# A change to a kernel

A Trainium2 kernel in raw Bass. Each change is traced through the code before it is run; then its result is given, and at the end why.

## The inputs

From the reference program:

~~~python
D_MODEL = 1024
BATCH = 1
SEQ = 256
DEPTH = 2
GRID_W = 64
CTX_LEN = 256
HEAD_DIM = 64
BLOCK = 128
WINDOW = 128
ROPE_BASE = 10000.0
NORM_EPS = 1e-6
NEG_INF = -1e30
N_BRANCH = 4
BRANCH_WIDTH = 256
RW_HEADS = 4
RW_WIDTH = RW_HEADS * HEAD_DIM
RW_DECAY_LORA = 64
RW_AAA_LORA = 64
RW_MV_LORA = 32
RW_GATE_LORA = 128
RW_GN_EPS = 64e-5
SW_HEADS = 4
SW_KV_HEADS = 2
MLA_HEADS = 4
MLA_NOPE = 64
MLA_ROPE = 32
MLA_V = 64
MLA_Q_RANK = 256
MLA_KV_RANK = 128
GA_HEADS = 4
GA_KV_HEADS = 2
D_FF = 3584
N_EXPERTS = 8
TOP_K = 2
D_FF_EXPERT = 3584
MOE_BLOCK = 128
IN_WIDTHS = (4 * RW_WIDTH,
             SW_HEADS * HEAD_DIM, SW_KV_HEADS * HEAD_DIM, SW_KV_HEADS * HEAD_DIM,
             MLA_Q_RANK, MLA_KV_RANK, MLA_ROPE,
             GA_HEADS * HEAD_DIM, GA_KV_HEADS * HEAD_DIM, GA_KV_HEADS * HEAD_DIM,
             N_BRANCH * D_MODEL)
kernel_name = 'hybrid_flow_backbone'
~~~

The reference program's inputs, by name, type and shape:

~~~text
x: float32 [1, 256, 1024]
c: float32 [1, 1024]
ctx: float32 [1, 256, 1024]
c_ctx: float32 [1024]
w_mod: float32 [2, 1024, 6144]
b_mod: float32 [2, 6144]
norm1: float32 [2, 1024]
norm2: float32 [2, 1024]
w_in: float32 [2, 1024, 6560]
w_branch: float32 [2, 4, 256, 1024]
w_out: float32 [2, 1024, 1024]
rw_mu: float32 [2, 2, 1024]
rw_w0: float32 [2, 2, 256]
rw_w1: float32 [2, 2, 256, 64]
rw_w2: float32 [2, 2, 64, 256]
rw_a0: float32 [2, 2, 256]
rw_a1: float32 [2, 2, 256, 64]
rw_a2: float32 [2, 2, 64, 256]
rw_v0: float32 [1, 256]
rw_v1: float32 [1, 256, 32]
rw_v2: float32 [1, 32, 256]
rw_g1: float32 [2, 256, 128]
rw_g2: float32 [2, 128, 256]
rw_k_k: float32 [2, 256]
rw_k_a: float32 [2, 256]
rw_r_k: float32 [2, 256]
rw_ln_w: float32 [2, 256]
rw_ln_b: float32 [2, 256]
sw_sink: float32 [2, 4]
mla_q_norm: float32 [2, 256]
mla_w_uq: float32 [2, 256, 384]
mla_kv_norm: float32 [2, 128]
mla_w_ukv: float32 [2, 128, 512]
ga_q_norm: float32 [2, 64]
ga_k_norm: float32 [2, 64]
ffn_w1: float32 [1, 1024, 3584]
ffn_w3: float32 [1, 1024, 3584]
ffn_w2: float32 [1, 3584, 1024]
moe_router: float32 [1, 1024, 8]
moe_w1: float32 [1, 8, 1024, 3584]
moe_w3: float32 [1, 8, 1024, 3584]
moe_w2: float32 [1, 8, 3584, 1024]
final_norm: float32 [1024]
~~~

## The kernel

This version passes the check below. Parts that the changes do not touch are left out, as marked.

~~~python
import numpy as np
import concourse.bass as bass
from concourse import mybir
from contextlib import ExitStack
P = 128
D = 1024
KD = D // P
CTX = 256
LAT = 256
TOK = CTX + LAT
DEPTH = 2
UW = 2048
UC = UW // KD
RING = 4
MOE_RING = 7
HALF = UW // 2
CH = 128
NCH = TOK // CH
HD = 64
EXPERTS = 8
FF = 3584
FT = FF // P
PAIRS = FF // UC
SLOTS = 128
MOE_UNITS = 3 * PAIRS
# ... lines 26 to 31 stand in the diff
UNSPLIT = [2] + list(range(7, 2 * PAIRS, 4)) + [33, 38]
SPLIT = [q for q in range(MOE_UNITS) if q not in UNSPLIT]
MOD_UNITS = 6 * D // UC
# ... lines 35 to 54 left out
CN = {}
# ... lines 56 to 60 left out
    CN[_name] = _n
# ... lines 62 to 109 left out
QC, KC, VC, PTB = 20, 24, 28, 34
# ... lines 111 to 113 left out
ROWS = 43
# ... lines 115 to 124 left out
        rows, cols = key
        return self.ap[rows, cols.start - CTX:cols.stop - CTX]
class Book:
# ... lines 128 to 130 left out
    def tick(self, sem, *step):
        by = 1 + self.left_out.pop(sem.name, 0)
        self.count[sem.name] = self.count.get(sem.name, 0) + by
        self.marks[step] = (sem.name, self.count[sem.name])
        return sem, by
    def leave_out(self, sem):
        self.left_out[sem.name] = self.left_out.get(sem.name, 0) + 1
    def same(self, step, other):
        self.marks[other] = self.marks[step]
    def again(self, sem):
        self.count[sem.name] = 0
    def reached(self, sem):
        return self.count.get(sem.name, 0)
def backbone(nc, wstream, small, vecs, consts, router, xin, out, known):
# ... lines 145 to 147 left out
    with ctx:
        def sb(name, shape, dt=F32):
            return ctx.enter_context(nc.sbuf_tensor(name, shape, dt))
        def sem(name):
            return ctx.enter_context(nc.semaphore(name))
        ring = sb("ring", [P, RING, UW])
        high_at = nc.sbuf_base
        ring_at = high_at - 4 * RING * UW
        sb("weights_high_room", [P, 4, HALF])
        xT = sb("xT", [P, KD, TOK])
        hT_at = nc.sbuf_base
# ... lines 159 to 167 stand in the diff
        gain = sb("gain", [P, DEPTH, 2, KD, 2])
        mu0 = sb("mu0", [P, KD])
        omka = sb("omka", [P, 2])
        half = sb("half", [P, 2, 2, NCH])
# ... lines 172 to 181 left out
        rs = sb("rs", [P, 4])
        token_root = sb("token_root", [P, 4])
        bank = [ctx.enter_context(nc.psum_tensor(f"bank{i}", [P, TOK], F32)) for i in range(8)]
        unit_loaded = [sem(f"unit_loaded{i}") for i in range(RING)]
        moe_loaded = [sem(f"moe_loaded{i}") for i in range(MOE_RING)]
        unit_used = sem("unit_used")
        x_loaded, vec_loaded, const_loaded = sem("x_loaded"), sem("vec_loaded"), sem("const_loaded")
        small_loaded, router_loaded, out_stored = sem("small_loaded"), sem("router_loaded"), sem("out_stored")
        norm_mods_loaded = sem("norm_mods_loaded")
        early_mod_loaded = [sem(f"early_mod_loaded{i}") for i in range(EARLY_MODS - EARLY_RING)]
        products = sem("products")
        vectors = sem("vectors")
        scalars = sem("scalars")
        pooled = sem("pooled")
        tick = book.tick
        by_name = {s.name: s for s in (unit_used, products, vectors, scalars, pooled)}
        def done(*step):
            name, value = book.known.get(step, ("products", 1))
            return by_name[name], value
        def T(i, n=1):
            return arena[:, i, :] if n == 1 else arena[:, i:i + n, :]
        def V(name, i=0, n=1):
            return vec[:, VEC[name] + i:VEC[name] + i + n]
        def C(name, n=128, at=0):
            return cn[:, CN[name] + at:CN[name] + at + n]
        def S(name, at=0, n=128):
# ... lines 208 to 276 left out
        picked = sb("picked", [P, 2, 8])
# ... lines 278 to 280 left out
        pass_rank, pass_gate = sb("pass_rank", [P, 2, PASSES + 1]), sb("pass_gate", [P, 2, PASSES + 1])
        ftm = T(0, 4).rearrange("p a b -> p (a b)").rearrange("p (t d) -> p t d", t=2)
        acc = T(4, 4).rearrange("p a b -> p (a b)").rearrange("p (k t) -> p k t", k=KD)
        def part(name, shape, at):
            return nc.alloc_sbuf_tensor_at(name, shape, F32R, offset=at)
# ... lines 286 to 289 left out
        more = T(25, 12).rearrange("p a b -> p (a b)").rearrange("p (s w) -> p s w", s=MOE_RING - RING)
# ... lines 291 to 296 left out
                   "gates": (split_tiles("h_high_gates", 8), h_low),
# ... lines 298 to 316 left out
        def high_turn(q, wide):
            return split_units(wide).index(q)
# ... lines 319 to 333 left out
        def order_room(name, shape, at, dt=F32):
# ... lines 335 to 338 left out
        count8, place8, room8, more8, until8, since8, left8 = (
# ... lines 340 to 344 left out
        halves_of = (T(10)[0:SMALL, :], T(11)[0:SMALL, :])
        gact = T(12).rearrange("p (a f) -> p a f", a=2)
        ghid = T(13).rearrange("p (a f) -> p a f", a=2)
        ys = part("y_rows_high", [P, D], tile_at(21))
        yl = part("y_rows_low", [P, D], tile_at(41))
# ... lines 350 to 355 stand in the diff
        by_name.update({s.name: s for s in (e_products, e_scalars, e_vectors, moe_used)})
        def per_pass(s):
            return MOE_UNITS if s is moe_used else book.known.get(("pass", s.name), 1)
        def in_pass(i, *step):
            name, value = book.known.get(step, ("e_products", 1))
# ... lines 361 to 379 left out
        def _(sp):
# ... lines 381 to 389 left out
            for u in range(RING, DENSE_UNITS):
                if u in norm_mods_at:
                    part_, room_free = norm_mods_at[u]
# ... lines 393 to 447 left out
        def _(pe):
            def mm(o, lhsT, rhs, first=True, last=True):
                return nc.tensor.matmul(o, lhsT, rhs, start=first, stop=last)
# ... lines 451 to 457 left out
            half = [0]
# ... lines 459 to 464 left out
            def half_done(ins, j, *step):
                u, _ = half_at(j)
                ins.then_inc(*tick(unit_used if j % 2 else products, *step))
                book.same(step, ("used", j))
            def project(o, w, stage, l, cols, width=P):
                high, low = h_parts[stage]
                for k in range(KD):
                    pe.wait_ge(*done("h low", stage, l, k))
                    left = (w[0][:, k * P:k * P + width], w[1][:, k * P:k * P + width])
# ... lines 474 to 532 left out
                    ins = nc.tensor.matmul(bank[b][:, 2 * t:2 * t + 2], T(NSQ[tag[0]] + k)[:, at:at + P], C("ones", 2),
                                           start=first and t == 0, stop=last, skip_group_check=True)
# ... lines 535 to 860 left out
            def attention_in(l):
                outs, own_cols, lat = attention_products(l), slice(lo(l), TOK), slice(CTX, TOK)
                def product(n):
                    j, *w = next_half()
                    _, _, cols = outs[n]
# ... lines 866 to 979 left out
            def attention(l):
                pairs, mods = pairs_of(l), ATTENTION_MODS[l]
                def scores(n):
                    br, q, nk, _, hs = pairs[n]
# ... lines 984 to 993 left out
                    for a in range(0, nk, LAT):
                        masked = band and a == CTX
                        for s, h in enumerate(hs):
                            if br == 1:
                                left, right = T(QC + h)[0:96, q:q + P], T(KC + h)[0:96, a:a + LAT]
                            else:
                                tq, tk = ((SWQ, SWK), None, (GAQ, GAK))[br]
                                half_rows = slice(HD * (h // 2), HD * (h // 2) + HD)
                                left, right = T(tq + h % 2)[half_rows, q:q + P], T(tk)[half_rows, a:a + LAT]
# ... lines 1003 to 1008 left out
                def head(n):
                    br, q, nk, _, hs = pairs[n]
# ... lines 1011 to 1065 left out
            def merge(l):
                cols = slice(lo(l), TOK)
                last = len(pairs_of(l)) - 1
# ... lines 1069 to 1132 left out
            def dense_ffn(l):
# ... lines 1134 to 1150 left out
                last = range(FT - 3, FT)
# ... lines 1152 to 1192 left out
            def turn_tokens(half):
                for k in range(4):
                    pe.wait_ge(*done("h", 1, 2, 4 * half + k))
                for t, at in token_blocks(slice(CTX, TOK)):
# ... lines 1197 to 1200 left out
                    ins.then_inc(*tick(products, "tokens turned", i))
# ... lines 1202 to 1205 left out
            nc.tensor.matmul(bank[6][:, 8:16], C("ones"), picked[:, 0, :], start=False, stop=True, skip_group_check=True)
            mm(bank[6][:, 16:24], C("ones"), picked[:, 0, :], True, False)
            mm(bank[6][:, 16:24], C("ones"), picked[:, 1, :], False, True).then_inc(*tick(products, "ranks"))
            turn_tokens(0)
            turn_tokens(1)
            def gather_tokens(b, slots):
                for k in range(4):
                    for t in range(2):
# ... lines 1214 to 1234 stand in the diff
                        for o, left, cols, first, last in factors:
                            ins = mm(o, left[0].bitcast(F32), moe_slot(q)[0][:, cols], first, last)
                        return ins.then_inc(*tick(moe_used, kind, "spent", q))
                    high = moe_high(high_turn(q, wide))
                    pe.wait_ge(*(here("high", q) if split_here(q, wide) else before("next high", high_turn(q, wide))))
                    if not wide:
                        for o, left, cols, first, _ in factors:
                            mm(o, left[0], high[:, cols], first, False)
                        pe.wait_ge(*low_done)
                        for o, left, cols, _, last in factors:
                            ins = mm(o, left[0], low[:, cols], False, last)
                        return ins.then_inc(*tick(moe_used, kind, "spent", q))
# ... lines 1247 to 1255 stand in the diff
                def turn_hidden(p):
                    pe.wait_ge(*here("hidden", p))
                    if p >= 2:
                        pe.wait_ge(*here("hidden low", p - 2))
                    for c in range(2):
                        ins = nc.tensor.transpose(bank[5 - 3 * (p % 2)][:, c * P:(c + 1) * P],
                                                  ghid[:, p % 2, c * P:(c + 1) * P], C("ident"))
                    ins.then_inc(*tick(e_products, kind, "hidden turned", p))
                def scatter_last(g):
                    if g < 2:
                        pe.wait_ge(*before("y kept", g))
# ... lines 1267 to 1278 stand in the diff
                            else:
                                pe.wait_ge(half_added, small_turn(i) + (p - 1))
                        by_unit(q, [(bank[3 + p % 2][:], (xh[:, 4 * b + k, :], xl[:, 4 * b + k, :]),
                                     slice(k * TOK, (k + 1) * TOK), b == 0 and k == 0, b == 1 and k == 3)
# ... lines 1283 to 1293 stand in the diff
                    if p == 3:
                        for g in range(2, 4):
                            scatter_last(g)
                    if p == 5:
                        pe.wait_ge(*here("gates picked"))
                        pe.wait_ge(*here("added", 2))
                        for t in range(2):
                            mm(bank[0][:, LAT:LAT + 2], pm[:, 1, t, :], C("ones", 2), t == 0, t == 1)
# ... lines 1302 to 1323 stand in the diff
                    pe.wait_ge(*done("square", ("final",), k))
                    ins = token_sums(("final",), slice(CTX, TOK), 2, k, k == 0, k == KD - 1)
                if KD - 1 in some:
                    ins.then_inc(*tick(products, "mean square", ("final",)))
            pe.sem_inc(e_products, per_pass(e_products))
            pe.sem_inc(moe_used, MOE_UNITS)
            pe.wait_ge(*done("first picked"))
            for b in range(2):
                for t in range(2):
                    pe.wait_ge(*done("tokens kept", 2 * t + b))
                gather_tokens(b, SMALL).then_inc(*tick(products, "first gathered", b))
# ... lines 1335 to 1343 left out
            for g in range(4):
                if g >= 2:
                    pe.wait_ge(*done("last added", g - 2))
                else:
                    pe.wait_ge(*in_pass(again + (EXPERTS - 1), "y kept", g))
                    pe.wait_ge(*in_pass(again + (EXPERTS - 1), "gathered low", g))
# ... lines 1350 to 1355 left out
        def _(act):
            act.dma_start(cn[:, 0:FIRST_CN], consts[:, 0:FIRST_CN]).then_inc(const_loaded, 16)
            def f(o, i, func, **kw):
                return nc.scalar.activation(o, i, func, **kw)
# ... lines 1360 to 1388 left out
            def h_high(stage, l, k, cols):
                high, _ = h_parts[stage]
# ... lines 1391 to 1462 left out
            for l in range(DEPTH):
# ... lines 1464 to 1558 left out
                def across(n):
                    _, second = ends(groups[n][0])
# ... lines 1561 to 1565 left out
                def across_second(n):
                    first, _ = ends(groups[n][0])
                    copy(FW[first, 1], by_head(3, 0, first), ("W", "W product"), n)
                def solve(n):
                    _, second = ends(groups[n][0])
# ... lines 1571 to 1682 left out
                scale = [HD ** -0.5, 96 ** -0.5, HD ** -0.5]
# ... lines 1684 to 1696 left out
                def turned(n):
# ... lines 1698 to 1753 left out
                if l == 0:
                    weights_high(at + FFN_AT + 4)
                    def hidden_high(k):
                        act.wait_ge(*done("hidden", l, k))
                        f(hid_high[:, k % 4, :], T(k), ACT.Copy).then_inc(*tick(scalars, "hidden high", l, k))
                    for t in range(FT):
                        act.wait_ge(*done("w1", l, t))
                        if t >= 2:
                            act.wait_ge(*done("hidden", l, t - 2))
                        f(T(28 + t % 2), bank[t % 4][:], ACT.Silu).then_inc(*tick(scalars, "silu", l, t))
# ... lines 1764 to 1771 left out
            for i in (0, 2, 1, 3):
                act.wait_ge(*done("tokens turned", i))
                f(ftm[:, i // 2, i % 2 * 512:i % 2 * 512 + 512], bank[TURN_BANK[i]][:], ACT.Copy)\
                    .then_inc(*tick(scalars, "tokens kept", i))
            first_high(AHEAD - 1)
            def expert_pass(i, wide_next=False):
# ... lines 1778 to 1783 stand in the diff
                def before(*step):
                    return in_pass(i - 1, *step)
                def keep(o, src, after, *name):
                    act.wait_ge(*here(*after))
                    f(o, src, ACT.Copy).then_inc(*tick(e_scalars, kind, *name))
                def high(q):
# ... lines 1790 to 1794 left out
                    f(moe_high(high_turn(q, wide)), moe_slot(q)[0], ACT.Copy).then_inc(*tick(e_scalars, kind, "high", q))
                def next_high(q):
# ... lines 1797 to 1799 left out
                    f(moe_high(q), moe_slot(u)[0], ACT.Copy).then_inc(*tick(e_scalars, kind, "next high", q))
# ... lines 1801 to 1804 left out
                def gate(p):
                    act.wait_ge(*here("spent", 2 * p + 1))
                    if p >= 2:
                        act.wait_ge(*here("hidden", p - 2))
                    f(gact[:, p % 2, :], bank[3 + p % 2][:, 0:UC], ACT.Silu).then_inc(*tick(e_scalars, kind, "silu", p))
                def second_half(p):
                    act.wait_ge(*here("spent", 2 * p + 1))
                    if p >= 2:
                        act.wait_ge(*here("hidden", p - 2))
                    f(halves_of[p % 2], bank[3 + p % 2][SMALL:SLOTS, :], ACT.Copy).then_inc(half_out, 1)
# ... lines 1815 to 1825 stand in the diff
                        second_half(p)
# ... lines 1827 to 1848 stand in the diff
                        act.wait_ge(*here("spent", MOE_UNITS - 1))
# ... lines 1850 to 1855 stand in the diff
                pass_end(e_scalars, kind)
            for b in range(2):
                act.wait_ge(*done("first gathered", b))
                f(xh[:, 4 * b:4 * b + 4, 0:SMALL], bank[b][:, 0:4 * SMALL].rearrange("p (k t) -> p k t", k=4), ACT.Copy)\
                    .then_inc(*tick(scalars, "first kept", b))
# ... lines 1861 to 1875 left out
        def _(dve):
# ... lines 1877 to 1882 left out
            def chain(ins):
                fresh[0] += 1
                ins.then_inc(*tick(vectors, "chain", fresh[0]))
                own()
# ... lines 1887 to 1917 left out
                    ins = vx.tensor_tensor_scan(scan8[:, t, :], C("ones", 8), pick[:, t, :], 0.0, ALU.mult, ALU.add)
# ... lines 1919 to 1986 left out
            def scale_x(tag, cols, l=None, stage=None):
# ... lines 1988 to 1995 left out
                scale = bank[{"n1": 3, "n2": 4}[tag[0]]]
# ... lines 1997 to 2095 left out
                    ins = vx.tensor_tensor_scan(s[:, cc], C("ones"), w[:, cc], 0.0, ALU.mult, ALU.add)
# ... lines 2097 to 2135 left out
            def carry_across(l, m):
                _, second = ends(groups[m][0])
# ... lines 2138 to 2194 left out
            def mask_r(l, n):
                up, _ = ways(groups[n][0])
# ... lines 2197 to 2201 left out
            def mask_k(l, n, p):
                up, _ = ways(groups[n][0])
# ... lines 2204 to 2313 left out
            def attention(l):
                pairs = pairs_of(l)
                scale = [HD ** -0.5, 96 ** -0.5, HD ** -0.5]
# ... lines 2317 to 2433 left out
            for l in range(DEPTH):
# ... lines 2435 to 2451 left out
                if l == 0:
                    at = LAYER_START[l]
                    weights_low(at + FFN_AT + 4)
                    def hidden_low(k):
                        dve.wait_ge(*done("hidden high", l, k))
                        step(vx.tensor_tensor(hid_low[:, k, :], T(k), hid_high[:, k % 4, :].bitcast(F32), ALU.subtract),
                             "hidden low", l, k)
                    for t in range(FT):
                        if t % 2 == 0:
                            weights_low(at + FFN_AT + 2 * t + 6)
                        dve.wait_ge(*done("silu", l, t))
                        dve.wait_ge(*done("w3", l, t))
                        step(vx.tensor_tensor(T(t), T(28 + t % 2), bank[4 + t % 4][:], ALU.mult), "hidden", l, t)
# ... lines 2465 to 2471 left out
                    for t in range(KD):
                        dve.wait_ge(*done("down product", l, t))
                        residual(l, 2, t, bank[t])
# ... lines 2475 to 2480 stand in the diff
            def pick_tokens(e, wide):
                for t in range(2):
                    for at, numbers in slot_parts(wide):
                        ins = vx.tensor_scalar(pm[:, 0, t, at], numbers, pass_rank[:, t, bass.ds(e, 1)], None,
# ... lines 2485 to 2495 left out
            for b in range(2):
                dve.wait_ge(*done("first kept", b))
# ... lines 2498 to 2517 left out
            def order_experts():
                vx.memset(over_f[:], 0.0)
                chain(vx.scalar_tensor_tensor(left8[:], count8[:], 8.0, C("lane8", 8), ALU.mult, ALU.subtract))
                chain(vx.tensor_scalar(left8[:, 0:1], left8[:, 0:1], 16.0 * TOK, None, ALU.add))
                chain(vx.tensor_tensor(over8[:], by_rows_of(left8[:], 8), by_columns_of(left8[:], 8), ALU.is_gt))
                chain(vx.reduce_sum(place8[:], over8[:], AX.X))
# ... lines 2524 to 2529 stand in the diff
                    chain(vx.scalar_tensor_tensor(more8[:], left8[:], n * SMALL + 0.5, more8[:], ALU.is_gt, ALU.add))
            def turns():
                chain(vx.tensor_tensor_scan(until8[:], C("ones", 8), more8[:], 0.0, ALU.mult, ALU.add))
                chain(vx.tensor_tensor(since8[:], until8[:], more8[:], ALU.subtract))
# ... lines 2534 to 2538 left out
                chain(vx.tensor_tensor(chosen[:, 0:n, :], by_rows_of(place8[:], n), by_columns_of(C("iota", n, 1), n),
                                       ALU.is_equal))
                chain(vx.tensor_tensor(chosen[:, n:n + m, :], by_rows_of(until8[:], m), by_columns_of(C("iota", m), m),
                                       ALU.is_gt))
                chain(vx.tensor_tensor(chosen_of[:, n:n + m, :], by_rows_of(since8[:], m), by_columns_of(C("iota", m), m),
                                       ALU.is_le))
# ... lines 2545 to 2553 left out
                chain(vx.scalar_tensor_tensor(shift_of[:], C("iota", m), float(SMALL), shift_of[:], ALU.mult, ALU.add))
# ... lines 2555 to 2565 left out
            def pick_gates(i):
                for t in range(2):
                    for at, numbers in slot_parts(not is_small(i)):
                        ins = vx.tensor_scalar(pm[:, 1, t, at], numbers, pass_rank[:, t, bass.ds(i, 1)],
                                               pass_gate[:, t, bass.ds(i, 1)], ALU.is_equal, ALU.mult)
                return ins
# ... lines 2572 to 2577 stand in the diff
                def here(*step):
                    return in_pass(i, kind, *step)
                def before(*step):
                    return in_pass(i - 1, *step)
                def low(q):
# ... lines 2583 to 2586 left out
                    rest(q, high_turn(q, wide)).then_inc(*tick(e_vectors, kind, "low", q))
                def add_last(g):
                    dve.wait_ge(*here("scattered", g))
                    add_rows(g).then_inc(*tick(e_vectors, kind, "added", g))
                def hidden_low(p):
                    dve.wait_ge(*here("hidden kept", p))
                    to = slice(0, SLOTS if wide else SMALL)
                    rest_of = gl[:, 2 * p:2 * p + 2, :] if wide else gh[:, 2 * p:2 * p + 2, SMALL:SLOTS]
                    vx.tensor_tensor(rest_of, bank[5 - 3 * (p % 2)][:, 0:LAT].rearrange("p (k t) -> p k t", k=2)[:, :, to],
                                     gh[:, 2 * p:2 * p + 2, to].bitcast(F32), ALU.subtract)\
                        .then_inc(*tick(e_vectors, kind, "hidden low", p))
                def hidden(p):
                    dve.wait_ge(*here("silu", p))
                    if p >= 2:
                        dve.wait_ge(*here("hidden turned", p - 2))
                    vx.tensor_tensor(ghid[:, p % 2, :], gact[:, p % 2, :], bank[3 + p % 2][:, UC:2 * UC], ALU.mult)\
                        .then_inc(*tick(e_vectors, kind, "hidden", p))
# ... lines 2604 to 2607 left out
                def small_hidden(p):
                    dve.wait_ge(*here("silu", p))
                    if p >= 2:
# ... lines 2611 to 2617 stand in the diff
                rest(head, AHEAD - 1).then_inc(*tick(e_vectors, kind, "low", head))
                for p in range(PAIRS):
# ... lines 2620 to 2625 stand in the diff
                        add_half(p)
                    low(2 * p + AHEAD + 1)
                    if not wide:
# ... lines 2629 to 2644 stand in the diff
                    rest_of = xl[:, 4 * b:4 * b + 4, :] if wide_next else xh[:, 4 * b:4 * b + 4, SMALL:SLOTS]
# ... lines 2646 to 2655 stand in the diff
                for n in range(2):
                    dve.wait_ge(*here("y high", n))
                    half_of = slice(n * 512, (n + 1) * 512)
# ... lines 2659 to 2664 stand in the diff
            for i in range(BIG_PASSES[-1] + 1):
                expert_pass(i, i + 1 in BIG_PASSES)
            with dve.Fori(BIG_PASSES[-1] + 1, EXPERTS) as i:
# ... lines 2668 to 2672 left out
            for g in range(4):
                dve.wait_ge(*done("last scattered", g))
# ... lines 2675 to 2685 left out
def layouts(x, ctx, c, c_ctx, w_mod, b_mod, norm1, norm2, w_in, w_branch, w_out, rw_mu, rw_w0, rw_w1, rw_w2,
# ... lines 2687 to 2691 left out
    def put(tiles):
        nonlocal n
        k, _, w = tiles.shape
# ... lines 2695 to 2718 left out
    def merge(l):
        gates = w_in[l].reshape(KD, P, -1)[:, :, 2464:]
# ... lines 2721 to 2750 left out
        wide = e[i, :2 * PAIRS].reshape(PAIRS, 2, P, KD // 2, 2, UC)
# ... lines 2752 to 2790 left out
    tokens = np.concatenate([ctx[0], x[0]], 0)
# ... lines 2792 to 2826 left out
    put("sin64", np.tile(np.sin(a), (4, 1)))
# ... lines 2828 to 2838 left out
    put("iota", np.tile(np.arange(256.0), (P, 1)))
# ... lines 2840 to 2850 left out
    for _ in range(2):
# ... lines 2852 to 2859 left out
~~~

## The check

Each version is built for the chip and then run in the instruction-level simulator with its race detector on. The run must end, and the outputs must be finite and agree with the reference within bounds. A version can fail by a data race, a semaphore race, a deadlock, NaN or inf, wrong values, a read of memory that it has not written, or a refusal by the build. The simulator fills memory that was never written with NaN and refuses most reads of bytes that still belong to an earlier tile.

## Change 1, to the kernel above

~~~diff
--- before.py
+++ after.py
@@ -26,6 +26,7 @@
 AHEAD = 3
 SMALL = SLOTS // 2
 BIG_PASSES = (1, 2)
+LARGEST = BIG_PASSES[0]
 LAST_TURN = 2
 AGAIN = 5
 PASSES = EXPERTS + AGAIN
@@ -159,9 +160,11 @@
         hT = sb("hT", [P, KD, TOK])
         arena_at = nc.sbuf_base
         arena = sb("arena", [P, NT, TOK])
+        vfirst_at = nc.sbuf_base
         vfirst = sb("vfirst", [P, 2, TOK])
         sm = sb("sm", [P, NSM])
         vec = sb("vec", [P, NVEC])
+        cn_at = nc.sbuf_base
         cn = sb("cn", [P, NCN])
         csil = sb("csil", [P, KD, 32])
         modT = sb("modT", [P, DEPTH, 48, 2])
@@ -350,6 +353,18 @@
         slot_gate = rs[:, 0:1]
         pm = T(23).rearrange("p (g t s) -> p g t s", g=2, t=2)
         ptg = part("slot_rows", [P, LAT], tile_at(24))
+        past_layers, past_tables = vfirst_at, (cn_at + 4 * CN["sin64"] + 31) // 32 * 32
+        gh2 = part("more_hidden", [P, FT, SLOTS], past_layers)
+        ptg2 = part("more_slot_rows", [P, LAT], past_layers + 4 * FT * SLOTS)
+        ghid2 = nc.alloc_sbuf_tensor_at("more_ghid", [P, UC], F32, offset=past_layers + 4 * (FT * SLOTS + LAT))
+        x2 = part("more_tokens", [P, KD, SLOTS], past_tables)
+        ys2 = part("more_rows_high", [P, D], past_tables)
+        halves2 = nc.alloc_sbuf_tensor_at("more_halves", [P, 2, UW // KD * 2], F32, offset=past_tables + 4 * D)
+        yl2 = part("more_rows_low", [P, D], past_tables + 4 * D)
+        slot_gate2 = rs[:, 1:2]
+        pm2 = T(ROWS).rearrange("p (g t s) -> p g t s", g=2, t=2)
+        more_products, more_scalars, more_vectors = sem("more_products"), sem("more_scalars"), sem("more_vectors")
+        by_name.update({s.name: s for s in (more_products, more_scalars, more_vectors)})
         e_products, e_scalars, e_vectors = sem("e_products"), sem("e_scalars"), sem("e_vectors")
         moe_used = sem("moe_used")
         half_out, half_added = sem("half_out"), sem("half_added")
@@ -1214,21 +1229,38 @@
                         ins = mm(bank[b][:, k * slots:(k + 1) * slots], ftm[:, t, (4 * b + k) * P:(4 * b + k + 1) * P],
                                  pm[:, 0, t, 0:slots], t == 0, t == 1)
                 return ins
-            def scatter_rows(g):
+            def gather_more():
+                for k in range(KD):
+                    for t in range(2):
+                        ins = mm(bank[3][:, k * SMALL:(k + 1) * SMALL], ftm[:, t, k * P:(k + 1) * P], pm2[:, 0, t, 0:SMALL],
+                                 t == 0, t == 1)
+                ins.then_inc(*tick(more_products, "more gathered"))
+            def turn_more(p):
+                pe.wait_ge(*done("more hidden", p))
+                if p >= 2:
+                    pe.wait_ge(*done("more hidden low", p - 2))
+                for c in range(2):
+                    ins = nc.tensor.transpose(bank[5 - 3 * (p % 2)][:, LAT + c * P:LAT + (c + 1) * P],
+                                              ghid2[:, c * P:(c + 1) * P], C("ident"))
+                ins.then_inc(*tick(more_products, "more turned", p))
+            def scatter_rows(g, more=False):
+                parts = [(ys, ptg), (yl, ptg)] + ([(ys2, ptg2), (yl2, ptg2)] if more else [])
                 for c in range(2):
                     cols = slice((2 * g + c) * P, (2 * g + c + 1) * P)
-                    mm(bank[g % 2][:, c * LAT:(c + 1) * LAT], ys[:, cols], ptg[:, :], True, False)
-                    ins = mm(bank[g % 2][:, c * LAT:(c + 1) * LAT], yl[:, cols], ptg[:, :], False, True)
+                    for n, (y, rows_at) in enumerate(parts):
+                        ins = mm(bank[g % 2][:, c * LAT:(c + 1) * LAT], y[:, cols], rows_at[:, :], n == 0,
+                                 n == len(parts) - 1)
                 return ins
             def expert_pass(i, wide_next=False):
                 wide = not is_small(i)
                 kind = "wide" if wide else "small"
                 slots_next = SLOTS if wide_next else SMALL
+                full = isinstance(i, int) and i == LARGEST
                 def here(*step):
                     return in_pass(i, kind, *step)
                 def before(*step):
                     return in_pass(i - 1, *step)
-                def by_unit(q, factors, low_done):
+                def by_unit(q, factors, low_done, more=(), more_room=()):
                     low = moe_slot(q)[1]
                     if not wide and q in UNSPLIT:
                         pe.wait_ge(moe_loaded[q % MOE_RING], i * (16 * MOE_UNITS // MOE_RING) + 16 * (q // MOE_RING + 1))
@@ -1247,9 +1279,15 @@
                     for o, left, cols, first, _ in factors:
                         mm(o, left[0], high[:, cols], first, False)
                         mm(o, left[1], high[:, cols], False, False)
+                    for room_free in more_room:
+                        pe.wait_ge(*room_free)
+                    for o, left, cols, first, _ in more:
+                        mm(o, left, high[:, cols], first, False)
                     pe.wait_ge(*low_done)
                     for o, left, cols, _, last in factors:
                         ins = mm(o, left[0], low[:, cols], False, last)
+                    for o, left, cols, _, last in more:
+                        ins = mm(o, left, low[:, cols], False, last)
                     return ins.then_inc(*tick(moe_used, kind, "spent", q))
                 book.again(moe_used)
                 book.again(e_products)
@@ -1267,12 +1305,16 @@
                         pe.wait_ge(*before("gathered low", g))
                     else:
                         pe.wait_ge(*here("added", g - 2))
-                    scatter_rows(g).then_inc(*tick(e_products, kind, "scattered", g))
+                    if isinstance(i, int) and i == LARGEST + 1:
+                        pe.wait_ge(*done("more y kept", 1))
+                    scatter_rows(g, isinstance(i, int) and i == LARGEST + 1).then_inc(*tick(e_products, kind, "scattered", g))
                 for p in range(PAIRS):
                     for b in range(2):
                         q = 2 * p + b
                         if q == 0:
                             pe.wait_ge(*before("gathered low", 1))
+                            if full:
+                                pe.wait_ge(*done("more tokens low"))
                         if b == 0 and p >= 2:
                             if wide:
                                 pe.wait_ge(*here("hidden", p - 2))
@@ -1283,11 +1325,16 @@
                                     for k in range(4)],
                                 None if not wide and q in UNSPLIT else
                                 here("low", q) if high_turn(q, wide) >= AHEAD - 1 else
-                                before("next low", high_turn(q, wide)))
+                                before("next low", high_turn(q, wide)),
+                                [(bank[6 + p % 2][:], x2[:, 4 * b + k, :], slice(k * TOK, (k + 1) * TOK),
+                                  b == 0 and k == 0, b == 1 and k == 3) for k in range(4)] if full else (),
+                                () if not full or b else [done("more half added", p - 2) if p >= 2 else before("y kept", p)])
                         if not wide and b == 0 and p >= 2:
                             turn_hidden(p - 2)
                     if wide and p or p == PAIRS - 1:
                         turn_hidden(p - 1)
+                    if full and p:
+                        turn_more(p - 1)
                     if p == 1:
                         for g in range(2):
                             scatter_last(g)
@@ -1302,22 +1349,45 @@
                         for t in range(2):
                             ins = nc.tensor.transpose(bank[0][:, t * P:(t + 1) * P], pm[:, 0, t, :], C("ident"))
                         ins.then_inc(*tick(e_products, kind, "gates turned"))
+                        if full:
+                            pe.wait_ge(*done("more gates picked"))
+                            pe.wait_ge(*here("added", 3))
+                            for t in range(2):
+                                mm(bank[1][:, LAT:LAT + 2], pm2[:, 1, t, :], C("ones", 2), t == 0, t == 1)
+                            for t in range(2):
+                                ins = nc.tensor.transpose(bank[1][:, t * P:(t + 1) * P], pm2[:, 0, t, :], C("ident"))
+                            ins.then_inc(*tick(more_products, "more gates turned"))
                 pe.wait_ge(*here("tokens picked"))
                 for b in range(2):
                     pe.wait_ge(*(here("added", 3) if b else here("gates kept")))
+                    if full and b:
+                        pe.wait_ge(*done("more gates kept"))
                     gather_tokens(b, slots_next).then_inc(*tick(e_products, kind, "gathered", b))
+                if isinstance(i, int) and i + 1 == LARGEST:
+                    pe.wait_ge(*done("more tokens picked"))
+                    gather_more()
                 for q in range(PAIRS):
                     if q == 0:
                         pe.wait_ge(*here("hidden low", PAIRS - 5))
+                        if full:
+                            pe.wait_ge(*done("more hidden low", PAIRS - 5))
                     if q >= PAIRS - 4:
                         pe.wait_ge(*here("hidden low", q))
+                        if full:
+                            pe.wait_ge(*done("more hidden low", q))
                     by_unit(2 * PAIRS + q,
                             [(bank[6 + n][:], (gh[:, 2 * q + c, :], gl[:, 2 * q + c, :]),
                               slice(c * D + n * 512, c * D + n * 512 + 512), q == 0 and c == 0, q == PAIRS - 1 and c == 1)
                              for c in range(2) for n in range(2)],
-                            None if not wide and 2 * PAIRS + q in UNSPLIT else here("low", 2 * PAIRS + q))
+                            None if not wide and 2 * PAIRS + q in UNSPLIT else here("low", 2 * PAIRS + q),
+                            [(bank[n][:], gh2[:, 2 * q + c, :],
+                              slice(c * D + n * 512, c * D + n * 512 + 512), q == 0 and c == 0, q == PAIRS - 1 and c == 1)
+                             for c in range(2) for n in range(2)] if full else (),
+                            [here("gathered low", b) for b in range(2)] if full and q == 0 else ())
                     if q == LAST_TURN:
                         turn_hidden(PAIRS - 1)
+                        if full:
+                            turn_more(PAIRS - 1)
                 pass_end(e_products, kind)
             def final_sums(some):
                 for k in some:
@@ -1778,6 +1848,7 @@
                 wide = not is_small(i)
                 kind = "wide" if wide else "small"
                 to = slice(0, SLOTS if wide else SMALL)
+                full = isinstance(i, int) and i == LARGEST
                 book.again(e_scalars)
                 def here(*step):
                     return in_pass(i, kind, *step)
@@ -1815,11 +1886,27 @@
                 def small_gate(p):
                     act.wait_ge(half_added, small_turn(i) + (p + 1))
                     f(gact[to, p % 2, :], halves_of[p % 2][:, 0:UC], ACT.Silu).then_inc(*tick(e_scalars, kind, "silu", p))
+                def more_half(p):
+                    if p >= 2:
+                        act.wait_ge(*done("more hidden", p - 2))
+                    f(halves2[0:SMALL, p % 2, :], bank[6 + p % 2][SMALL:SLOTS, :], ACT.Copy)\
+                        .then_inc(*tick(more_scalars, "more half out", p))
+                def more_gate(p):
+                    act.wait_ge(*done("more half added", p))
+                    f(halves2[0:SMALL, p % 2, 0:UC], halves2[0:SMALL, p % 2, 0:UC], ACT.Silu)\
+                        .then_inc(*tick(more_scalars, "more silu", p))
+                def keep_more(p):
+                    act.wait_ge(*done("more turned", p))
+                    f(gh2[:, 2 * p:2 * p + 2, 0:SMALL],
+                      bank[5 - 3 * (p % 2)][:, LAT:TOK].rearrange("p (k t) -> p k t", k=2)[:, :, 0:SMALL], ACT.Copy)\
+                        .then_inc(*tick(more_scalars, "more hidden kept", p))
                 f(es[:, 2:3], V("eps"), ACT.Silu)
                 for p in range(PAIRS):
                     high(2 * p + AHEAD)
                     if wide:
                         gate(p)
+                        if full:
+                            more_half(p)
                     else:
                         if p >= 2:
                             keep_hidden(p - 2)
@@ -1827,22 +1914,36 @@
                     high(2 * p + AHEAD + 1)
                     if not wide:
                         small_gate(p)
+                    if full:
+                        more_gate(p)
                     if wide and p or p == PAIRS - 1:
                         keep_hidden(p - 1)
+                    if full and p:
+                        keep_more(p - 1)
                     if p == 5:
                         act.wait_ge(*here("gates turned"))
                         f(slot_gate, bank[0][:, LAT:LAT + 1], ACT.Copy)
                         keep(ptg[:, :], bank[0][:, 0:LAT], ("gates turned",), "gates kept")
+                        if full:
+                            act.wait_ge(*done("more gates turned"))
+                            f(slot_gate2, bank[1][:, LAT:LAT + 1], ACT.Copy)
+                            f(ptg2[:, :], bank[1][:, 0:LAT], ACT.Copy).then_inc(*tick(more_scalars, "more gates kept"))
                 for b in range(2):
                     slots_next = SLOTS if wide_next else SMALL
                     act.wait_ge(*here("spent", 2 * PAIRS - 1))
                     keep(xh[:, 4 * b:4 * b + 4, 0:slots_next],
                          bank[b][:, 0:4 * slots_next].rearrange("p (k t) -> p k t", k=4), ("gathered", b),
                          "gathered kept", b)
+                if isinstance(i, int) and i + 1 == LARGEST:
+                    act.wait_ge(*done("more gathered"))
+                    f(x2[:, :, 0:SMALL], bank[3][:].rearrange("p (k t) -> p k t", k=KD), ACT.Copy)\
+                        .then_inc(*tick(more_scalars, "more tokens kept"))
                 for q in range(2 * PAIRS + AHEAD, MOE_UNITS):
                     high(q)
                     if q == 2 * PAIRS + AHEAD + LAST_TURN:
                         keep_hidden(PAIRS - 1)
+                        if full:
+                            keep_more(PAIRS - 1)
                 for q in range(AHEAD):
                     if q == AHEAD - 1:
                         act.wait_ge(*here("gates kept"))
@@ -1850,6 +1951,10 @@
                         for n in range(2):
                             f(ys[:, n * 512:(n + 1) * 512], bank[6 + n][:], ACT.Copy, scale=slot_gate)\
                                 .then_inc(*tick(e_scalars, kind, "y high", n))
+                        if full:
+                            for n in range(2):
+                                f(ys2[:, n * 512:(n + 1) * 512], bank[n][:], ACT.Copy, scale=slot_gate2)\
+                                    .then_inc(*tick(more_scalars, "more y high", n))
                     next_high(q)
                 act.wait_ge(*here("next high", AHEAD - 1))
                 f(es[:, 3:4], V("eps"), ACT.Copy)
@@ -2475,6 +2580,19 @@
                         if t >= 2:
                             add_square(("n1", 1), t - 1, slice(0, TOK))
                     weights_low(LAYER_START[1] + 2)
+            def pick_more():
+                for t in range(2):
+                    for at in (0, SMALL):
+                        ins = vx.tensor_scalar(pm2[:, 0, t, at:at + SMALL], C("iota", SMALL, SLOTS),
+                                               pass_rank[:, t, LARGEST:LARGEST + 1], None, ALU.is_equal)
+                return ins
+            def pick_more_gates():
+                for t in range(2):
+                    for at in (0, SMALL):
+                        ins = vx.tensor_scalar(pm2[:, 1, t, at:at + SMALL], C("iota", SMALL, SLOTS),
+                                               pass_rank[:, t, LARGEST:LARGEST + 1], pass_gate[:, t, LARGEST:LARGEST + 1],
+                                               ALU.is_equal, ALU.mult)
+                return ins
             def slot_parts(wide):
                 return [(slice(0, SLOTS), C("iota", SLOTS))] if wide else \
                     [(slice(a, a + SMALL), C("iota", SMALL)) for a in (0, SMALL)]
@@ -2524,6 +2642,8 @@
             def rooms():
                 chain(vx.tensor_scalar(room8[:], place8[:], BIG_PASSES[0] - 0.5, float(SLOTS - SMALL), ALU.is_gt, ALU.mult))
                 chain(vx.scalar_tensor_tensor(room8[:], place8[:], BIG_PASSES[-1] + 0.5, room8[:], ALU.is_lt, ALU.mult))
+                chain(vx.tensor_scalar(more8[:], place8[:], float(LARGEST), float(SMALL), ALU.is_equal, ALU.mult))
+                chain(vx.tensor_tensor(room8[:], room8[:], more8[:], ALU.add))
                 chain(vx.tensor_tensor(left8[:], count8[:], room8[:], ALU.subtract))
                 chain(vx.tensor_scalar(more8[:], left8[:], SMALL + 0.5, None, ALU.is_gt))
                 for n in (2, 3):
@@ -2572,6 +2692,7 @@
             def expert_pass(i, wide_next=False):
                 wide = not is_small(i)
                 first = isinstance(i, int) and i == 0
+                full = isinstance(i, int) and i == LARGEST
                 kind = "wide" if wide else "small"
                 slots_next = SLOTS if wide_next else SMALL
                 book.again(e_vectors)
@@ -2611,7 +2732,25 @@
                         dve.wait_ge(*here("hidden turned", p - 2))
                     vx.tensor_tensor(ghid[0:SMALL, p % 2, :], gact[0:SMALL, p % 2, :], halves_of[p % 2][:, UC:2 * UC],
                                      ALU.mult).then_inc(*tick(e_vectors, kind, "hidden", p))
+                def add_more(p):
+                    dve.wait_ge(*done("more half out", p))
+                    vx.tensor_tensor(halves2[0:SMALL, p % 2, :], halves2[0:SMALL, p % 2, :], bank[6 + p % 2][0:SMALL, :],
+                                     ALU.add).then_inc(*tick(more_vectors, "more half added", p))
+                def more_hidden(p):
+                    dve.wait_ge(*done("more silu", p))
+                    if p:
+                        dve.wait_ge(*done("more turned", p - 1))
+                    vx.tensor_tensor(ghid2[0:SMALL, :], halves2[0:SMALL, p % 2, 0:UC], halves2[0:SMALL, p % 2, UC:2 * UC],
+                                     ALU.mult).then_inc(*tick(more_vectors, "more hidden", p))
+                def more_hidden_low(p):
+                    dve.wait_ge(*done("more hidden kept", p))
+                    vx.tensor_tensor(gh2[:, 2 * p:2 * p + 2, SMALL:SLOTS],
+                                     bank[5 - 3 * (p % 2)][:, LAT:TOK].rearrange("p (k t) -> p k t", k=2)[:, :, 0:SMALL],
+                                     gh2[:, 2 * p:2 * p + 2, 0:SMALL].bitcast(F32), ALU.subtract)\
+                        .then_inc(*tick(more_vectors, "more hidden low", p))
                 dve.wait_ge(*before("next high", AHEAD - 1))
+                if full:
+                    vx.memset(ghid2[SMALL:SLOTS, :], 0.0)
                 if not wide:
                     vx.memset(ghid[SMALL:SLOTS, :, :], 0.0)
                 head = split_units(wide)[AHEAD - 1]
@@ -2620,6 +2759,8 @@
                     low(2 * p + AHEAD)
                     if wide:
                         hidden(p)
+                        if full:
+                            add_more(p)
                     else:
                         if p >= 2:
                             hidden_low(p - 2)
@@ -2629,16 +2770,24 @@
                         small_hidden(p)
                     if wide and p or p == PAIRS - 1:
                         hidden_low(p - 1)
+                    if full:
+                        if p:
+                            more_hidden_low(p - 1)
+                        more_hidden(p)
                     if p in (1, 3):
                         add_last(p - 1)
                         add_last(p)
                     if p == 2:
                         pick_gates(i).then_inc(*tick(e_vectors, kind, "gates picked"))
+                        if full:
+                            pick_more_gates().then_inc(*tick(more_vectors, "more gates picked"))
                     if first and p < len(beside):
                         beside[p]()
                     if p == 9:
                         dve.wait_ge(*here("gates turned"))
                         pick_tokens(i + 1, wide_next).then_inc(*tick(e_vectors, kind, "tokens picked"))
+                        if isinstance(i, int) and i + 1 == LARGEST:
+                            pick_more().then_inc(*tick(more_vectors, "more tokens picked"))
                 for b in range(2):
                     dve.wait_ge(*here("gathered kept", b))
                     dve.wait_ge(*here("hidden", PAIRS - 1))
@@ -2646,10 +2795,17 @@
                     vx.tensor_tensor(rest_of, bank[b][:, 0:4 * slots_next].rearrange("p (k t) -> p k t", k=4),
                                      xh[:, 4 * b:4 * b + 4, 0:slots_next].bitcast(F32), ALU.subtract)\
                         .then_inc(*tick(e_vectors, kind, "gathered low", b))
+                if isinstance(i, int) and i + 1 == LARGEST:
+                    dve.wait_ge(*done("more tokens kept"))
+                    vx.tensor_tensor(x2[:, :, SMALL:SLOTS], bank[3][:].rearrange("p (k t) -> p k t", k=KD),
+                                     x2[:, :, 0:SMALL].bitcast(F32), ALU.subtract)\
+                        .then_inc(*tick(more_vectors, "more tokens low"))
                 for q in range(2 * PAIRS + AHEAD, MOE_UNITS):
                     low(q)
                     if q == 2 * PAIRS + AHEAD + LAST_TURN:
                         hidden_low(PAIRS - 1)
+                        if full:
+                            more_hidden_low(PAIRS - 1)
                 for q in range(AHEAD - 1):
                     dve.wait_ge(*here("next high", q))
                     rest(split_units(wide_next)[q], q).then_inc(*tick(e_vectors, kind, "next low", q))
@@ -2659,6 +2815,13 @@
                     vx.scalar_tensor_tensor(yl[:, half_of], bank[6 + n][:], slot_gate,
                                             ys[:, half_of].bitcast(F32), ALU.mult, ALU.subtract)\
                         .then_inc(*tick(e_vectors, kind, "y kept", n))
+                if full:
+                    for n in range(2):
+                        dve.wait_ge(*done("more y high", n))
+                        half_of = slice(n * 512, (n + 1) * 512)
+                        vx.scalar_tensor_tensor(yl2[:, half_of], bank[n][:], slot_gate2,
+                                                ys2[:, half_of].bitcast(F32), ALU.mult, ALU.subtract)\
+                            .then_inc(*tick(more_vectors, "more y kept", n))
                 dve.wait_ge(*here("y kept", 1))
                 vx.memset(mx[:, 3:4], 0.0)
                 pass_end(e_vectors, kind)
~~~

### Trace

Step 1. Hunks in order, contents only.
- `LARGEST = 1`. Two saved offsets, `vfirst_at` and `cn_at`.
- New views. Past layers: `gh2` 14336 B, `ptg2` 1024 B, `ghid2` 1024 B. Past tables: `x2` and `ys2` share 4096 B, and `halves2` and `yl2` share the next 4096 B. Also `slot_gate2`, `pm2` = T(43) and three semaphores `more_*`.
- PE: `gather_more` (bank 3), `turn_more` (banks 5/2, columns 256 to 511), and a scatter with four terms (banks 0/1).
- `by_unit` gets `more` and `more_room`. Gate/up extras go to banks 6/7, down extras to banks 0/1, and gates go through bank 1.
- ACT: `more_half`, `more_gate`, `keep_more`, the copy to `x2`, and `ys2`.
- DVE: `pick_more`, `pick_more_gates`, `rooms`, `add_more`, `more_hidden`, `more_hidden_low`, the low part of `x2`, and `yl2`.

Step 2. Space and contents. The new views add no allocation. Past layers need 16384 B from `vfirst`, of which `vfirst` supplies 4096, so `sm` is covered in part. NSM, NVEC and the place of `eps` are left out, as is the order of the tables after `sin64`. Nothing can be concluded from these.

Step 3. Routing. `C("iota", SMALL, SLOTS)` gives n=64 at=128, so ranks 128 to 191. `rooms` adds 64 for the expert at place 1. Both column halves of `pm2` are written before the transpose reads all 128. The values are consistent.

Step 4. Is bank 3 free for `gather_more` in pass 0? Its last unit was p=12. At p=13 `turn_hidden(12)` waits for `here("hidden", 12)`, and that follows silu 12, which waits on `half_added`. Both readers are finished. Later, pass 1's unit 0 waits for `done("more tokens low")`. This closes.

Step 5. Could the new waits lock? At trip p, `more_hidden(p)` needs "more turned" p-1. PE gives that after unit 2p+1, needing "more hidden" p-1 and "more hidden low" p-3, both from earlier DVE trips. ACT `more_gate(p)` needs `add_more(p)`, which precedes every dependent DVE wait of that trip. At p=5, "more gates picked" comes from DVE trip 2 and "added" 3 from trip 3. No cycle appears. The `more_*` semaphores each rise from one engine only, so no wait has two possible sources.

Step 6. Banks 6/7 in gate/up of pass 1. Unit 0 waits for `before("y kept", 0)`, unit 2 for `before("y kept", 1)`, and unit 4 for "more half added" 0. Unit 26 (p=13) writes bank 7 after "more half added" 11. Within a trip ACT reads partitions 64 to 127 and DVE then reads 0 to 63 after "more half out". These are ordered.

Step 7. Who holds banks 6/7 when the down products start? Unit 28 has q=0, whose factors write `bank[6 + n]`. Bank 7's last readers are `more_half(13)` and `add_more(13)`. PE waits between unit 27 and that write are:
- `turn_hidden(12)`: "hidden" 12 and "hidden low" 10.
- `turn_more(12)`: "more hidden" 12 and "more hidden low" 10.
- the gathers: "tokens picked" (DVE trip 9), "gates kept", "added" 3 and "more gates kept".
- q=0: "hidden low" 9 and "more hidden low" 9.
- `here("high", 28)`: ACT issues `high(2 * p + AHEAD + 1)` = 28 at p=12.

DVE trip 12 ends with `more_hidden(12)`, and `add_more(13)` comes in trip 13. ACT's `more_half(13)` follows `gate(13)`, also after `high(28)`. None of the waits reaches either.

Step 8. Does `more_room` repair this? It holds `here("gathered low", b)`, which DVE increments after `add_more(13)`. In `by_unit`, however, `mm(o, left[0], high[:, cols], first, False)` over the factors comes before `for room_free in more_room`. The first product into bank 7 has start set and may overwrite p=13's sums while ACT and DVE read them. `low_done` is also later. Bank 6 is safe, since "more hidden" 12 follows `add_more(12)`. The bank 7 accesses have no order.

Step 9. Banks 5/2, met earlier. At p=1, `turn_hidden(0)` writes bank 5 columns 0 to 255 and increments "hidden turned". ACT's `keep_hidden(0)` may then read. PE goes on with `turn_more(0)`, waiting only for "more hidden" 0, and transposes into bank 5 columns 256 to 511. DVE increments that in trip 0, before its `hidden_low(0)` in trip 1. Nothing orders PE's write against the ACT or DVE read. The columns differ, but the Trainium skill's PSUM page says different addresses in one bank and quadrant still collide, and asks for guards by bank. This repeats at every trip of pass 1.

Step 10. The rest. The down extras in banks 0/1 come after `more_room`, so the gathered reads are done. `ys2` over `x2` comes long after unit 27. `yl2` over `halves2` follows the turned and kept chain. The pass 2 scatter waits for "more y kept" 1. Operands are of the kinds already used: DVE reads one PSUM tensor at a time, and GpSimd touches no bank.

Step 11. Weighing. Two unordered PSUM pairs stand in pass 1: the shared bank 5/2 from trip 1 on, and the overwrite of bank 7 at unit 28. The first is met earliest; the second overlaps the very bytes and is missing on every path through the printed waits. Hidden table sizes are a lesser risk. The forecast is a report by the race detector.

Verdict before the run: it fails with a data race (chance of passing: 7 in 100).

### Result

The version failed with a data race.

~~~text
PsumBankConflict: PSUM bank conflict (core 0): Activation READ(bank5) and the earlier PE WRITE(bank5) both use PSUM bank 5, partitions 0-31, and nothing orders them: the earlier instruction is PE instruction #10425 and engine Activation is only synchronized with PE instructions through #10423.
Prior Instruction I-15276 :  PE Matmult out=[dt.float32@bank5_set+384:[[512, 128], [1, 128]]] in=[dt.float32@cn_set+132:[[3412, 128], [1, 128]], dt.float32@more_ghid_90_set+128:[[256, 128], [1, 128]]] start_tensor_calc=True stop_tensor_calc=True is_transpose=True tile_size=(128, 128) tile_position=(0, 0)  update:S[more_products]++1
Current Instruction I-21680 : ACT Activation wait:S[e_products]>=43 out=[dt.float32r@hidden_high_70_set:[[3584, 128], [1, 256]]] in=[dt.float32@bank5_set:[[512, 128], [1, 256]], 0, 1, 0] func=ActivationFunctionType.Copy  update:S[e_scalars]++1
~~~

## Trying a fix

Step 9: PE #10425 is `turn_more(0)`'s `bank5_set+384` transpose; Activation I-21680 is `keep_hidden(0)`, synchronized only through #10423. The reads must follow both transposes; DVE's `hidden_low` must also follow `keep_more`. Step 8's bank 7 gap needs "more half added" 13 before unit 28.

~~~diff
--- before.py
+++ after.py
@@ -1372,4 +1372,5 @@
                         if full:
                             pe.wait_ge(*done("more hidden low", PAIRS - 5))
+                            pe.wait_ge(*done("more half added", PAIRS - 1))
                     if q >= PAIRS - 4:
                         pe.wait_ge(*here("hidden low", q))
@@ -1918,4 +1919,6 @@
                         more_gate(p)
                     if wide and p or p == PAIRS - 1:
+                        if full:
+                            act.wait_ge(*done("more turned", p - 1))
                         keep_hidden(p - 1)
                     if full and p:
@@ -1942,4 +1945,6 @@
                     high(q)
                     if q == 2 * PAIRS + AHEAD + LAST_TURN:
+                        if full:
+                            act.wait_ge(*done("more turned", PAIRS - 1))
                         keep_hidden(PAIRS - 1)
                         if full:
@@ -2712,4 +2717,6 @@
                 def hidden_low(p):
                     dve.wait_ge(*here("hidden kept", p))
+                    if full:
+                        dve.wait_ge(*done("more hidden kept", p))
                     to = slice(0, SLOTS if wide else SMALL)
                     rest_of = gl[:, 2 * p:2 * p + 2, :] if wide else gh[:, 2 * p:2 * p + 2, SMALL:SLOTS]
~~~

Banks 5 and 2 now pass in turn from both PE transposes to both ACT copies to both DVE subtractions. Bank 7 is drained before the down products. Each added wait looks for work that needs nothing after it: `add_more(p)` precedes `hidden_low(p - 1)`, and `more_gate(p)` precedes `keep_hidden(p - 1)`. Left-out `high` and `low` waits are a small deadlock risk. The larger risk is a table or vector in the reused space that is still read. Chance of passing: 66 in 100.

The patched version passed the check.

The pass confirms that this order and the reused space hold in the check; the patched version was not run on a chip. No run tested the bank 7 wait alone, so it is not proven. The patch cures the fault and gives up overlap: `keep_hidden` beside the second transposes, `keep_more` beside `hidden_low`. A wait for "hidden low" `p` in `turn_more` could be another place, which no run tested; it would hold PE instead.

## Why change 1 failed

Two engines on one PSUM bank and quadrant must be ordered, even at different columns. The message says so, and so does the Trainium skill's PSUM page, which measured TensorE-write with ScalarE-read collisions at disjoint columns on trn2, with error 1004 and wrong reads. On a chip the error would be raised, and the read could return wrong data, when the two accesses overlap in time.

Before the change `keep_hidden` and `hidden_low` had the bank to themselves: the next `turn_hidden` into it waited for "hidden low" `p - 2`, which follows "hidden kept".

The trace in hindsight. Step 9 decided it. Its "This repeats at every trip of pass 1" is false: trip 0 turns nothing, so it is trips 1 to 13 plus the last turn at `LAST_TURN`. Step 9 also leaves out ACT's `keep_more` beside DVE's `hidden_low`, two unordered reads of one bank, which the patched version orders. So Step 11's "Two unordered PSUM pairs" counts too few.

Steps 7 and 8 name a second fault, bank 7 overwritten at unit 28. The code supports it, but no message shows it; the patched version has the wait it lacked. Step 2's open doubt about the aliased tables is eased by the pass, since the patched version keeps those placements.

To carry over. When a change adds a second PSUM product in unused columns of a bank, check every new access of that bank, read or write, against every access of it by another engine, old or new, by bank and quadrant rather than by column.
